# A change to a kernel

A Trainium2 kernel in raw Bass. Each change is traced through the code before it is run; then its result is given, and at the end why.

## The inputs

From the reference program:

~~~python
D_MODEL = 1024
BATCH = 1
SEQ = 512
DEPTH = 1
GRID_W = 64
CTX_LEN = 256
N_MOD = 6
DIFF_HEADS = 4
DIFF_DH = 64
DIFF_VD = 2 * DIFF_DH
ATTN_WIDTH = DIFF_HEADS * DIFF_VD
HY_WIDTH = D_MODEL - ATTN_WIDTH
HY_ORDER = 2
HY_DIRS = 2
HY_EMB_DIM = 33
HY_BANDS = (HY_EMB_DIM - 1) // 2
HY_FILTER_ORDER = 64
HY_DECAY_TARGET = 1e-2
HY_FAST_DECAY_PCT = 0.3
HY_SLOW_DECAY_PCT = 1.5
Q_COLS = DIFF_HEADS * 2 * DIFF_DH
K_COLS = Q_COLS
V_COLS = ATTN_WIDTH
HY_COLS = (HY_ORDER + 1) * HY_WIDTH
IN_COLS = Q_COLS + K_COLS + V_COLS + HY_COLS
MIX_WIDTH = ATTN_WIDTH + HY_WIDTH
D_FF = 2816
SHORT_CONV = 3
ROPE_BASE = 10000.0
QBLOCK = 128
EPS = 1e-6
F32 = jnp.float32
MEM_LEN = 256
MIX_WIDTH_2 = D_MODEL
HGRN_WIDTH = MIX_WIDTH_2 // 2
MLSTM_WIDTH = MIX_WIDTH_2 - HGRN_WIDTH
HGRN_HEADS = 4
HGRN_HEAD_DIM = HGRN_WIDTH // HGRN_HEADS
MLSTM_HEADS = 4
MLSTM_HEAD_DIM = MLSTM_WIDTH // MLSTM_HEADS
CONV_WIDTH = 5
XATTN_HEADS = 4
XATTN_HEAD_DIM = D_MODEL // XATTN_HEADS
CHUNK = 64
def setup_inputs(seed=0):
    out = dict(first_inputs(seed))
    for name, value in second_inputs(seed + 1).items():
        if name != "x":
            out[name + "_2"] = value
    return out
def setup_inputs(seed=0):
    import zlib
    import numpy as np
    out = dict(_drawn_inputs(seed))
    spreads = {}
    factors = {'norm_mix': 8.0,
     'norm_ffn': 8.0,
     'lam_q1': 8.0,
     'lam_k1': 8.0,
     'lam_q2': 3.715,
     'lam_k2': 24.747,
     'subln': 8.0,
     'hy_conv_b': 8.0,
     'hy_freq': 8.0,
     'hy_norm': 8.0,
     'ffn_conv_b': 8.0,
     'norm_xattn_2': 8.0,
     'norm_mem_2': 7.825,
     'hgrn_norm_2': 2.779,
     'mlstm_conv_b_2': 8.0,
     'mlstm_norm_2': 3.15,
     'norm_mlp_2': 6.518}
    for name, (base, spread) in spreads.items():
        noise = np.random.default_rng([zlib.crc32(name.encode()), seed]).standard_normal(out[name].shape)
        drawn = base * np.exp(spread * noise) if base else spread * noise
        out[name] = __import__('jax').numpy.asarray(drawn.astype(out[name].dtype))
    for name, factor in factors.items():
        out[name] = (out[name] * factor).astype(out[name].dtype)
    return out
~~~

## The kernel

This version passes the check below. Parts that the changes do not touch are left out, as marked.

~~~python
import math
from contextlib import ExitStack
import concourse.bass as bass
from concourse import mybir
import numpy as np
F32 = mybir.dt.float32
I32 = mybir.dt.int32
ALU = mybir.AluOpType
ACT = mybir.ActivationFunctionType
AX = mybir.AxisListType.X
P = 128
D = 1024
L = 512
CTX = 256
MEM = 256
KD = D // P
NT = L // P
HEADS = 4
DH = 64
KEYS = CTX + L
FFT = KEYS // P
# ... lines 22 to 41 left out
PCOL = {}
# ... lines 43 to 47 left out
CCOL = {}
NCON = 0
# ... lines 50 to 55 stand in the diff
EARLY_MOD_AT = {"Kim_0_0": ["mod_0"], "Kim_0_3": ["mod_1"], "Kre_1_2": ["mod_2"], "Kim_1_1": ["mod_3"]}
MOD_AT = {at: [f"mod_{4 + n}"] for n, at in enumerate(
    [("Z", 0, 1), ("y", 0, 0), ("y", 0, 1), ("y", 0, 2), ("y", 0, 3), ("Z", 1, 1), ("Z", 1, 3), ("y", 1, 0)])}
def job_plan():
# ... lines 60 to 64 left out
        spectra += [f"Kre_{o}_{m}" for m in range(HC)] + [f"Kim_{o}_{m}" for m in range(HC)] + [f"Knyq_{o}"]
    for n in spectra:
# ... lines 67 to 73 stand in the diff
            j += [f"s_{n // NT}_{n % NT}_{m}_{e}" for m in (1, 0) for e in range(2)]
        if 2 <= n < HEADS * NT + 2:
            j += [f"wt_{(n - 2) // NT}_{(n - 2) % NT}_{e}" for e in range(2)]
        if n in HY_STEPS:
            j += [f"hy_{HY_STEPS.index(n)}"]
# ... lines 79 to 97 left out
    slabs2 = ["hi", "hg", "mq", "mk", "mv", "mo"]
    hg = hgrn_groups()
    for n, kind in enumerate(slabs2):
# ... lines 101 to 139 left out
    return {n: i for i, n in enumerate(j)}
def hgrn_groups():
# ... lines 142 to 146 left out
            out.append([f"lv_{h}_{bs}" for h in hs])
        out.append([f"lv_{h}_256" for h in hs] + [f"lv_{h}_512_{n}" for h in hs for n in range(2)])
# ... lines 149 to 155 stand in the diff
        a = FFH[0] // 2 * half
        s += [("up", n, f"up_{4 * n + 3}") for n in range(a, a + FFH[half] // 2)]
        s += [("down", n, f"down_{2 * n + 1}") for n in range(4 * half, 4 * half + 4)]
    s += [(f"in2", n, f"{k}_3") for n, k in enumerate(["hq", "ff", "fb", "hi", "hg", "mq", "mk", "mv", "mo"])]
    s += [("out2", n, f"out2_{4 * n + 3}") for n in range(2)]
    s += [("xk", n, f"xk_{4 * n + 3}") for n in range(2)] + [("xv", n, f"xv_{n}_1") for n in range(2)]
    s += [("xq", n, f"xq_{4 * n + 3}") for n in range(2)]
    s += [("xo", n, f"out3_{4 * n + 3}") for n in range(2)]
# ... lines 164 to 177 stand in the diff
    n += [(f"norm_o_{h}", 1) for h in range(HEADS)]
    n += [("norm_hy", HC)]
# ... lines 180 to 187 left out
def two_blocks(nc, io, out_dram):
# ... lines 189 to 194 left out
    with ExitStack() as ctx:
# ... lines 196 to 198 left out
        def sem(name):
            if name not in sems:
                sems[name] = ctx.enter_context(nc.semaphore(name))
            return sems[name]
# ... lines 203 to 206 left out
        arena = sb("arena", [P, TILES, 512])
# ... lines 208 to 227 left out
        def parts(name, a, n):
            return nc.alloc_sbuf_tensor_at(name, [P, n, 512], R32, offset=arena_at + 4 * 512 * a)[:]
        def tile(a):
            return arena[:, a, :]
# ... lines 232 to 241 left out
        Adft = words(0, 4 * 1024).rearrange("p (t f) -> p t f", t=NT)
# ... lines 243 to 254 left out
        hc = words(52, KD * CTX).rearrange("p (k t) -> p k t", k=KD)
# ... lines 256 to 262 left out
        mix = tiles(62, 8)
        hx1 = tiles(70, 8)
# ... lines 265 to 273 left out
        abuf = [words(8 + 3 * i, 2 * KEYS).rearrange("p (m t) -> p m t", m=2) for i in range(2)]
        obuf = tile(14)
        lam_in = words(80, 4 * DH).rearrange("p (a d) -> p a d", a=4)
# ... lines 277 to 282 stand in the diff
        ff_lo, ff_hi = parts("ff_lo", 16, FFH[0]), parts("ff_hi", 32, FFH[0])
        ffa = [tile(28 + n) for n in range(4)]
        hx = tiles(0, 8)
        hx_hi = parts("hx_hi", 62, 8)
        hx_lo = []
        for a, k in ((40, 4), (78, 2), (82, 2)):
            p_ = parts(f"hx_lo_{a}", a, k)
            hx_lo += [p_[:, n, :] for n in range(k)]
        W_hi_in2 = [parts(f"weights_hi_in2_{a}", a, 8).rearrange("p a c -> p (a c)") for a in (46, 54)]
# ... lines 292 to 298 left out
        mix2 = tiles(50, 8)
# ... lines 300 to 312 left out
        mix2_lo, mix2_hi = parts("mix2_lo", 50, 8), parts("mix2_hi", 42, 8)
        memT, hm, kmem = (words(a, KD * MEM).rearrange("p (k t) -> p k t", k=KD) for a in (16, 20, 28))
        hm_lo, hm_hi = (parts(n, a, 4).rearrange("p a c -> p (a c)").rearrange("p (k t) -> p k t", k=KD)
# ... lines 316 to 320 left out
        ao_lo, ao_hi = parts("ao_lo", 24, 8), parts("ao_hi", 16, 8)
        sq_lo, sq_hi = parts("sq_lo", 16, MH), parts("sq_hi", 32, MH)
# ... lines 323 to 332 left out
        def done(eng, name):
            eng.wait_ge(psum_full, jobs[name] + 1)
# ... lines 335 to 342 left out
        def loaded(eng, name):
            eng.wait_ge(sem("ld_" + name), 16)
        w_hi, w_lo = sem("w_hi"), sem("w_lo")
        x_hi, x_lo = sem("x_hi"), sem("x_lo")
        def slab_halves(kind, n):
            words_ = FFH[n // 4] * 256 if kind == "down" else 4096
# ... lines 349 to 354 stand in the diff
        sq_list = [(name, k, n) for name, (first, n) in norms.items() for k in range(n)]
        sq_count, c_ = [], {True: 0, False: 0}
# ... lines 357 to 369 left out
        def _(sp):
            def load(dst, src, name):
                sp.dma_start(dst, src).then_inc(sem("ld_" + name), 16)
            load(par[:], io["params"], "par")
            load(tile(60)[0:33, :], io["pos"], "pos")
            load(w123[0:64, 0:192], io["hy_w123"], "w123")
            load(con[:], io["consts"], "con")
            load(xin, io["xT"].rearrange("(k p) t -> p k t", p=P), "x")
            load(w4[0:64, :], io["hy_w4"], "w4")
            load(delta, io["delta"].partition_broadcast(P), "delta")
            def slot_free(s):
                if s >= 2:
                    done(sp, slab_list[s - 2][2])
# ... lines 383 to 393 left out
            load(Adft, io["dft"].rearrange("(t p) f -> p t f", p=P), "dft")
            slab("mod", 1, io["w_mod"], 512)
            load(lam_in, io["lam"].partition_broadcast(P).rearrange("p (a d) -> p a d", a=4), "lam")
            load(ctxT, io["ctxT"].rearrange("(k p) t -> p k t", p=P), "ctx")
            load(tiles(82, 2), io["rope"].rearrange("(a p) t -> p a t", p=P), "rope")
# ... lines 399 to 403 left out
            for n in range(3):
                slab("hy", n, io["w_in"], 1536 + 512 * n)
# ... lines 406 to 457 left out
            for k in range(KD):
                sp.wait_ge(normed, first + k + 1)
                sp.dma_start(out_dram[P * k:P * k + P, :], hx[:, k, :]).then_inc(sem("stored"), 16)
            sp.wait_ge(sem("stored"), 16 * KD)
        @block.tensor
        def _(pe):
            mm = nc.tensor.matmul
# ... lines 465 to 476 left out
            def landed(kind, n):
                s = slabs[kind, n][0]
                pe.wait_ge(w_landed[s % 2], 32 * (s // 2 + 1))
                return W[:, s % 2, :].rearrange("p (k c) -> p k c", k=KD)
# ... lines 481 to 495 left out
            def product(name, w, m, rhs, width=L, kk=KD):
                ps = begin(name)
                for k in range(kk):
                    ins = mm(ps[:, 0:width], w[:, k, P * m:P * m + P], rhs[:, k, 0:width], start=k == 0, stop=k == kk - 1)
                end(ins)
            def split_slab(kind, n):
                pe.wait_ge(w_lo, 2 * split_no[kind, n] + 2)
                s, _, end_ = slab_halves(kind, n)[1]
                k = end_ // 256 if kind == "down" else KD
                return [w[:, 0:end_].rearrange("p (k c) -> p k c", k=k) for w in (high(kind, n), W_lo[:, s, :])]
            def mm3(ps, lh, ll, rh, rl, start, stop):
                mm(ps, lh, rh, start=start, stop=False)
                mm(ps, lh, rl, start=False, stop=False)
                return mm(ps, ll, rh, start=False, stop=stop)
            seen_parts = [0]
            def operand(name, k):
                if name == "ao":
                    evicted(pe, f"xo_{k // 2}_{k % 2}")
                    return
                n = operand_no[name, k] + 1 - (KD if name == "mlp" else 0)
                if n > seen_parts[0]:
                    seen_parts[0] = n
                    pe.wait_ge(x_lo, n)
            def split_product(name, w, m, op, x2, width=L, order=range(KD)):
                ps = begin(name)
                c = slice(P * m, P * m + P)
                for n, k in enumerate(order):
                    operand(op, k)
                    ins = mm3(ps[:, 0:width], w[0][:, k, c], w[1][:, k, c], x2[0][:, k, 0:width], x2[1][:, k, 0:width],
                              n == 0, n == KD - 1)
                end(ins)
# ... lines 527 to 539 left out
            def first_products(kind, op, x2, width=L, middle=None, at=KD):
                w = split_slab(kind, 0)
                hi, lo = (lambda k, m, w_=w_: w_[:, k, P * m:P * m + P] for w_ in w)
                together([open_bank(f"{kind}_{m}") for m in range(4)], hi, lo, x2,
                         lambda k: pe.wait_ge(x_hi, operand_no[op, k] + 1), lambda k: operand(op, k), end, middle, at, width)
            def modulation(s):
                pe.wait_ge(sem("mod_summed"), s + 1)
                ps = begin(f"mod_{s}")
                for c in range(conditions(s)):
                    for m in range(4):
                        ins = mm(ps[:, 2 * m + c:2 * m + c + 1], mod_sums(s)[c][:, P * m:P * m + P], ones[:, 0:1], start=True, stop=True)
                end(ins)
            pe.wait_ge(sem("ones_ready"), 1)
            loaded(pe, "pos")
            loaded(pe, "w123")
            ps = begin("h1")
            end(mm(ps[0:64, :], w123[0:33, 0:64], posT[0:33, :], start=True, stop=True))
            for n in (1, 2):
                pe.wait_ge(sem("sin_done"), n)
                ps = begin(f"h{n + 1}")
                end(mm(ps[0:64, :], w123[0:64, 64 * n:64 * n + 64], hT[n - 1][0:64, :], start=True, stop=True))
            norm_sum("norm_x")
            pe.wait_ge(sem("sin_done"), 3)
            loaded(pe, "w4")
            for o in range(2):
                for t in range(NT):
                    for d in range(2):
                        ps = begin(f"h4_{o}_{t}_{d}")
                        end(mm(ps[:], hT[2][0:64, P * t:P * t + P], w4[0:64, 512 * (2 * o + d):512 * (2 * o + d) + 512],
                               start=True, stop=True))
            loaded(pe, "dft")
            for o in range(2):
# ... lines 572 to 575 left out
                for c, src in (("Kre", Psum_f[o]), ("Kim", Diff_f[o])):
                    for m in range(HC):
                        ps = begin(f"{c}_{o}_{m}")
                        f0 = (512 if c == "Kim" else 0) + P * m
                        for t in range(NT):
                            ins = mm(ps[:], Adft[:, t, f0:f0 + P], src[:, t, :], start=t == 0, stop=t == NT - 1)
# ... lines 582 to 584 left out
                for t in range(NT):
                    ins = mm(ps[0:1, :], Adft[:, t, 512:513], Psum_f[o][:, t, :], start=t == 0, stop=t == NT - 1)
                end(ins)
            norm_sum("norm_ctx", CTX)
            w = landed("k", 0)
            loaded(pe, "con")
            banks = [open_bank(f"k_{m}") for m in range(HEADS)]
            for k in range(KD):
                pe.wait_ge(sem("shifted"), k + 1)
                for m, ps in enumerate(banks):
                    ins = mm(ps[:], w[:, k, P * m:P * m + P], hx1[:, k, :], start=k == 0, stop=k == KD - 1)
                    if k == KD - 1:
                        end(ins)
            pe.wait_ge(sem("shifted"), 2 * KD)
            for m in range(HEADS):
                product(f"kc_{m}", w, m, hc, CTX)
            def rotate(c):
                for m in range(HEADS):
                    evicted(pe, f"{c}_{m}")
# ... lines 604 to 619 stand in the diff
                for n in range(2):
                    ps = begin(f"wt_{h}_{t}_{n}")
# ... lines 622 to 626 left out
            for m in range(HEADS):
                evicted(pe, f"kc_{m}")
            for n in range(HEADS * NT + 3):
                if n < HEADS * NT:
                    h, t = divmod(n, NT)
                    for m in (1, 0):
                        for e in range(2):
                            ps = begin(f"s_{h}_{t}_{m}_{e}")
                            end(mm(ps[:, 0:384], qT[64 * m:64 * m + 64, h, P * t:P * t + P],
                                   kall[64 * m:64 * m + 64, h, 384 * e:384 * e + 384], start=True, stop=True))
                if 2 <= n < HEADS * NT + 2:
# ... lines 638 to 643 stand in the diff
                if n >= 2 and (n - 2) % NT == NT - 1:
                    h = (n - 2) // NT
# ... lines 646 to 648 left out
                    for t in range(FFT):
                        evicted(pe, f"v_{t}")
                    ps = begin(f"o_{h}")
                    for j in range(FFT):
                        ins = mm(ps[:], vall[:, j, P * h:P * h + P], wT[j // 3][:, j % 3, :], start=j == 0, stop=j == FFT - 1)
# ... lines 654 to 656 left out
            for o in range(2):
                for c in range(HC):
                    if o == 0:
                        evicted(pe, f"hy_{c}")
                    else:
                        pe.wait_ge(sem("z_done"), c + 1)
                for t in range(NT):
                    ps = begin(f"zt_{o}_{t}")
                    for c in range(HC):
                        ins = nc.tensor.transpose(ps[:, P * c:P * c + P], u[:, c, P * t:P * t + P], ident)
# ... lines 667 to 672 stand in the diff
                        for t in range(NT):
                            ins = mm(ps[:], Adft[:, t, f0 + P * m:f0 + P * m + P], zt[:, t, :], start=t == 0, stop=t == NT - 1)
# ... lines 675 to 677 left out
                loaded(pe, "idft")
                for c in range(HC):
                    ps = begin(f"y_{o}_{c}")
                    for n, f in enumerate([0, 4, 1, 5, 2, 6, 3, 7]):
                        pe.wait_ge(sem("y_ready"), 8 * o + n + 1)
                        ins = mm(ps[:], Y[:, f, P * c:P * c + P], Bdft[:, f, :], start=n == 0, stop=n == 7)
# ... lines 684 to 689 left out
            first_products("out", "mix", (mix_hi, mix_lo), middle=lambda: norm_sum("norm_hy"), at=4)
            w = split_slab("out", 1)
            for m in range(4):
                split_product(f"out_{4 + m}", w, m, "mix", (mix_hi, mix_lo))
            norm_sum("norm_ffn")
            def up_jobs(half, u_, i, first=False):
                n0 = FFH[0] // 2 * half
                s, j0 = slabs["up", n0][0] + u_, jobs[f"up_{4 * n0}"]
                pe.wait_ge(w_lo, 2 * (split_no["up", n0] + u_ + 1) + 4 * i)
                wh, wl = (w[:, s % 2, :].rearrange("p (k a c) -> p k a c", k=KD, a=2) for w in (W_hi, W_lo))
                if u_ == 0:
# ... lines 701 to 703 left out
                    hi, lo = (lambda k, m, w_=w_: w_[:, k, m % 2, P * (m // 2):P * (m // 2) + P] for w_ in (wh, wl))
                    together([PS[n % 8] for n in js], hi, lo, (xn_hi, xn_lo), lambda k: pe.wait_ge(x_hi, operand_no["ffn", k] + 1),
                             lambda k: pe.wait_ge(x_lo, operand_no["ffn", k] + 1), lambda ins: ins.then_inc(psum_full, 1))
                    return
                for c in range(2):
                    for a in range(2):
                        n = j0 + 4 * u_ + 2 * c + a
                        pe.wait_ge(psum_free[n % 8], n // 8 + i)
                        for k in range(KD):
                            ins = mm3(PS[n % 8][:], wh[:, k, a, P * c:P * c + P], wl[:, k, a, P * c:P * c + P],
                                      xn_hi[:, k, :], xn_lo[:, k, :], k == 0, k == KD - 1)
                        ins.then_inc(psum_full, 1)
            def second_half_product(kind, n, kk, hi, lo, ready):
                w = split_slab(kind, n)
                for c in range(2):
                    ps = begin(f"{kind}_{2 * n + c}")
                    for k in range(kk):
                        if n % 4 == 0 and c == 0:
                            ready(k)
                        ins = mm3(ps[:], w[0][:, k, P * c:P * c + P], w[1][:, k, P * c:P * c + P], hi[:, k, :], lo[:, k, :],
                                  k == 0, k == kk - 1)
                    end(ins)
            for half in range(2):
# ... lines 727 to 733 left out
                for n in range(4 * half, 4 * half + 4):
                    second_half_product("down", n, FFH[half], ff_hi, ff_lo,
# ... lines 736 to 742 left out
            for k in range(KD):
                pe.wait_ge(x_hi, operand_no["hx", k] + 1)
# ... lines 745 to 833 left out
            for h in range(HEADS):
# ... lines 835 to 843 left out
                for d, c in enumerate("fb"):
                    order = range(NT) if d == 0 else range(NT - 1, -1, -1)
                    for kind in ("num", "den"):
                        ps = begin(f"{kind}_{h}_{c}")
                        for n, j in enumerate(order):
# ... lines 849 to 852 left out
                            lo, hi = (P * j, L) if d == 0 else (0, P * j + P)
                            lhs = Vm[:, j, P * h:P * h + P] if kind == "num" else ones[:]
# ... lines 855 to 922 left out
            with pe.Fori(0, MQ) as q:
                for n in range(4):
# ... lines 925 to 928 left out
                    if n == 0:
                        for j in js:
                            pe.wait_ge(psum_free[j % 8], j // 8 + 2 * q)
                        hi, lo = (lambda k, m, w_=w_: w_[:, k, P * m:P * m + P] for w_ in (wh, wl))
                        together([PS[j % 8] for j in js], hi, lo, (xn_hi, xn_lo), lambda k: pe.wait_ge(x_hi, operand_no["mlp", k] + 1),
                                 lambda k: pe.wait_ge(x_lo, operand_no["mlp", k] + 1 - KD), lambda ins: ins.then_inc(psum_full, 1))
# ... lines 935 to 948 left out
        def _(act):
# ... lines 950 to 955 left out
            def split_w(kind, n):
                s = slabs[kind, n][0]
                act.wait_ge(w_landed[s % 2], 32 * (s // 2 + 1))
                for s_, a, b in slab_halves(kind, n):
                    A(high(kind, n)[:, a:b], W[:, s_, a:b], ACT.Copy).then_inc(w_hi, 1)
            def split_x(dst, src, bias=None):
                f = ACT.Copy if bias is None else ACT.Identity
                A(dst, src, f, **({} if bias is None else {"bias": bias})).then_inc(x_hi, 1)
            def norm_squares(name, src, width=L, before=None):
# ... lines 965 to 968 left out
                for k in range(n):
                    i = first + k
                    if i >= 2:
                        pname, pk, pn = sq_list[i - 2]
                        if pk == pn - 1:
                            done(act, pname)
# ... lines 975 to 993 left out
            def shift(name, chunk, which, dst):
                first, n = norms[name]
                for k in range(KD):
                    act.wait_ge(normed, first + k + 1)
                    A(dst(k), dst(k), ACT.Identity, bias=mod[:, 8 * chunk + k, which:which + 1]).then_inc(sem("shifted"), 1)
            loaded(act, "par")
            act.wait_ge(sem("ones_ready"), 1)
            A(silu[:].rearrange("p k c -> p (k c)"), pc("cc", 0, 16), ACT.Silu).then_inc(sem("silu_ready"), 1)
            for n in range(3):
                if n == 2:
                    loaded(act, "x")
# ... lines 1005 to 1009 left out
            loaded(act, "delta")
            loaded(act, "con")
# ... lines 1012 to 1032 left out
            A(lam[:, 0:2], lam[:, 0:2], ACT.Exp).then_inc(sem("lam_exp"), 1)
            loaded(act, "ctx")
            norm_squares("norm_ctx", lambda k: ctxT[:, k, :], CTX)
# ... lines 1036 to 1041 stand in the diff
                    if n:
                        act.wait_ge(sem("rope_done"), m + 1)
                    free(A(raw[:, m, :], ps[:], ACT.Copy), f"{c}_{m}")
# ... lines 1045 to 1052 stand in the diff
                ps = full(act, f"hy_{m}")
                A(u[:, m, :], ps[:], ACT.Identity, scale=pc("hy_conv_w", 12 + m), bias=pc("hy_conv_b", m)).then_inc(sem("hy_mid"), 1)
            def weights_out(h, t):
                for n in range(2):
                    if h:
                        done(act, f"o_{h - 1}")
                    copy(wT[n][:, :, P * t:P * t + P], f"wt_{h}_{t}_{n}",
# ... lines 1060 to 1065 stand in the diff
                st = stat[:, n % 2, :]
                for m in (1, 0):
                    if m == 0 and n >= 2:
                        done(act, f"wt_{(n - 2) // NT}_{(n - 2) % NT}_1")
# ... lines 1070 to 1089 left out
            for o in range(2):
                for t in range(NT):
                    if o:
                        done(act, "Zim_0_3")
                    copy(zt[:, t, :], f"zt_{o}_{t}", PS[jobs[f"zt_{o}_{t}"] % 8][:])
                if o == 0:
                    for h in range(HEADS):
                        act.wait_ge(normed, sum(norms[f"norm_o_{h}"]))
                        split_x(mix_hi[:, h, :], mix[:, h, :])
            done(act, "Zim_1_3")
            split_w("out", 0)
            norm_stat("norm_hy", lambda k: u[:, k, :], features=HW, before=lambda k: act.wait_ge(sem("z_done"), HC + k + 1))
            first, n = norms["norm_hy"]
            for k in range(n):
                act.wait_ge(normed, first + k + 1)
                split_x(mix_hi[:, 4 + k, :], mix[:, 4 + k, :])
            split_w("out", 1)
            split_w("up", 0)
            norm_stat("norm_ffn", lambda k: x[:, k, :], before=lambda k: evicted(act, f"out_{k}"))
            first, n = norms["norm_ffn"]
            for k in range(n):
                act.wait_ge(normed, first + k + 1)
                split_x(xn_hi[:, k, :], xn[:, k, :], mod[:, 24 + k, 0:1])
            def gelu_tiles(half, i, u_, following):
# ... lines 1114 to 1116 left out
                if following is None:
                    s = slabs["up", n0][0] + u_ + 1
# ... lines 1119 to 1121 left out
                elif following:
                    split_w(*following)
# ... lines 1124 to 1148 left out
                    gelu_tiles(half, 2, u_, None if u_ < last - 1 else ("down", 4 * half))
# ... lines 1150 to 1224 left out
            for n, kind in enumerate(["hi", "hg", "mq", "mk", "mv", "mo"]):
# ... lines 1226 to 1234 left out
                if kind in ("mq", "mk"):
                    if kind == "mq":
                        for m in range(HC):
                            evicted(act, f"hg_{m}")
                            A(mix2[:, m, :], mix2[:, m, :], ACT.Silu).then_inc(sem("gate_ready"), 1)
# ... lines 1240 to 1273 left out
            def decay(h, d, c):
# ... lines 1275 to 1290 left out
                for n, j in enumerate(order[:-1]):
                    lo, hi = (P * j + P, L) if d == 0 else (0, P * j)
# ... lines 1293 to 1301 left out
            for h in range(HEADS):
                for d, c in enumerate("fb"):
                    decay(h, d, c)
                if h == 0:
                    for m in range(HC):
                        evicted(act, f"mo_{m}")
                        A(mix2[:, 4 + m, :], mix2[:, 4 + m, :], ACT.Sigmoid).then_inc(sem("gate_ready"), 1)
# ... lines 1309 to 1413 left out
        def _(dve):
# ... lines 1415 to 1429 left out
            def split_w(kind, n):
                no = split_no[kind, n]
                for i, (s, a, b) in enumerate(slab_halves(kind, n)):
                    dve.wait_ge(w_hi, 2 * no + i + 1)
                    V.tensor_tensor(W_lo[:, s, a:b], W[:, s, a:b], high(kind, n)[:, a:b].bitcast(F32), ALU.subtract).then_inc(w_lo, 1)
            def split_x(name, k, lo, value, hi, shift=None):
                dve.wait_ge(x_hi, operand_no[name, k] + 1)
                if shift is None:
                    ins = V.tensor_tensor(lo, value, hi.bitcast(F32), ALU.subtract)
                else:
                    ins = V.scalar_tensor_tensor(lo, value, shift, hi.bitcast(F32), ALU.add, ALU.subtract)
                return ins.then_inc(x_lo, 1)
# ... lines 1442 to 1460 left out
            def mod_products(s):
                n = slabs["mod", s][0]
                dve.wait_ge(w_landed[n % 2], 32 * (n // 2 + 1))
                if s >= 2:
                    done(dve, f"mod_{s - 2}")
                w = W[:, n % 2, :].rearrange("p (k c) -> p k c", k=KD)
                accs = mod_sums(s)
                for k in range(KD):
                    for c, acc in enumerate(accs):
# ... lines 1470 to 1472 left out
                        else:
                            ins = V.scalar_tensor_tensor(acc, w[:, k, :], g, acc, ALU.mult, ALU.add)
# ... lines 1475 to 1479 left out
            def mod_column(s):
# ... lines 1481 to 1483 left out
                free(V.tensor_tensor(mod[:, 4 * s:4 * s + 4, 0:n], ps[:, 0:8].rearrange("p (m c) -> p m c", c=2)[:, :, 0:n], b, ALU.add), f"mod_{s}")
            for n in range(3):
                sine_argument(n)
            for o in range(2):
                for t in range(NT):
# ... lines 1489 to 1502 left out
                    V.tensor_tensor(pf, pf, hb, ALU.add).then_inc(sem("filter_ready"), 1)
                    dve.wait_ge(sem("filter_ready"), NT * o + t + 1)
            loaded(dve, "lam")
            link(V.tensor_tensor(lam_prod, lam_in[:, 0:4:2, :], lam_in[:, 1:4:2, :], ALU.mult))
            V.tensor_reduce(lam[:, 0:2], lam_prod, AX, ALU.add).then_inc(sem("lam_sum"), 1)
# ... lines 1508 to 1516 left out
            link(V.scalar_tensor_tensor(gain_x[:], mod[:, 8:16, 0], 1.0, pc("norm_mix", 0, 8), ALU.add, ALU.mult))
            link(V.scalar_tensor_tensor(gain_c[:], mod[:, 8:16, 1], 1.0, pc("norm_mix", 0, 8), ALU.add, ALU.mult))
            normalise("norm_x", lambda k: xin[:, k, :], lambda k: gain_x[:, k:k + 1], lambda k: hx1[:, k, :])
            done(dve, "Knyq_1")
            normalise("norm_ctx", lambda k: ctxT[:, k, :], lambda k: gain_c[:, k:k + 1], lambda k: hc[:, k, :], CTX)
            dve.wait_ge(sem("lam_exp"), 1)
            link(V.tensor_tensor(lam[:, 3:4], lam[:, 1:2], lam[:, 0:1], ALU.subtract))
# ... lines 1524 to 1529 stand in the diff
                    V.tensor_tensor(rot_a[:, m, :], raw[:, m, :], cos, ALU.mult).then_inc(sem("rope_a"), 1)
                    ps = full(dve, f"{c}rot_{m}")
                    free(V.tensor_tensor(rot_b[:, m, :], ps[:], sin, ALU.mult), f"{c}rot_{m}")
                    dve.wait_ge(sem("rope_a"), n + m + 1)
# ... lines 1534 to 1540 stand in the diff
                dve.wait_ge(sem("hy_mid"), m + 1)
                ps = full(dve, f"hy_{m}")
                w = [pc("hy_conv_w", 12 * i + m) for i in (0, 2)]
                link(V.scalar_tensor_tensor(u[:, m, 1:L], ps[:, 0:L - 1], w[0], u[:, m, 1:L], ALU.mult, ALU.add))
                free(V.scalar_tensor_tensor(u[:, m, 0:L - 1], ps[:, 1:L], w[1], u[:, m, 0:L - 1], ALU.mult, ALU.add), f"hy_{m}")
            def combine(h, t):
# ... lines 1547 to 1551 left out
                link(V.tensor_tensor(st[:, 12:14], st[:, 8:12:2], st[:, 9:12:2], ALU.add))
# ... lines 1553 to 1556 left out
                V.scalar_tensor_tensor(w, abuf[n % 2][:, 1, :], st[:, 14:15], w, ALU.mult, ALU.add).then_inc(sem("w_ready"), 1)
# ... lines 1558 to 1569 left out
            def head_norm(h):
                normalise(f"norm_o_{h}", lambda k: obuf, lambda k: subln[:], lambda k: mix[:, h, :])
            def head_split(h):
                split_x("mix", h, mix_lo[:, h, :], mix[:, h, :], mix_hi[:, h, :])
# ... lines 1574 to 1583 left out
            for m in range(3 * HC):
                evicted(dve, f"hy_{m}")
            dve.wait_ge(sem("kim0"), 2)
            for o in range(2):
                if o:
                    done(dve, "y_0_3")
                mod_products(4 if o == 0 else 9)
                for m in range(HC):
# ... lines 1592 to 1608 left out
                    V.tensor_tensor(Y[:, 4 + m, :], Y[:, 4 + m, :], hyt[1], ALU.add).then_inc(sem("y_ready"), 1)
# ... lines 1610 to 1646 left out
            def gate_tiles(half, i, u_, following):
# ... lines 1648 to 1658 left out
                for n in (2 * u_, 2 * u_ + 1):
# ... lines 1660 to 1666 left out
                    V.scalar_tensor_tensor(f[:, 1:L], PS[ja % 8][:, 0:L - 1], w(0), f[:, 1:L], ALU.mult, ALU.add).then_inc(sem("ff_tap"), 1)
                    dve.wait_ge(sem("ff_tap"), t0 + n + 1 + 4 * i)
                    V.scalar_tensor_tensor(f[:, 0:L - 1], PS[ja % 8][:, 1:L], w(2 * FK), f[:, 0:L - 1], ALU.mult, ALU.add).then_inc(psum_free[ja % 8], 1)
# ... lines 1670 to 1672 left out
                for n in (2 * u_, 2 * u_ + 1):
                    f = ffa[n % 4]
                    dve.wait_ge(sem("ff_hi"), t0 + n + 1 + 4 * i)
                    lo, hi = (v[:, bass.ds(n + 4 * i, 1), :].rearrange("p a t -> p (a t)") if dyn else v[:, n + 4 * i, :]
                              for v in (ff_lo, ff_hi))
                    V.tensor_tensor(lo, f, hi.bitcast(F32), ALU.subtract).then_inc(sem("ff_lo"), 1)
# ... lines 1679 to 1696 left out
                    gate_tiles(half, 2, u_, None if u_ < last - 1 else ("down", 4 * half))
# ... lines 1698 to 1709 left out
            for d, (lf, kk, C) in enumerate(((lff, kf, Fc), (lfb, kb, Gc))):
                for m in range(HC):
# ... lines 1712 to 1717 left out
                    V.tensor_tensor_scan(C[:, c], reset, lf[:, c], 0.0, ALU.mult, ALU.add).then_inc(sem("lf_ready"), 1)
# ... lines 1719 to 1753 left out
            def exponents(hp, lev):
# ... lines 1755 to 1758 left out
                if lev == 0:
                    c = slice(1024 * hp, 1024 * hp + 1024)
                    V.tensor_tensor(A_, kf[:, c], kb[:, c], ALU.add).then_inc(sem("A_ready"), 1)
# ... lines 1762 to 1798 left out
            def projection_out(kind, m):
# ... lines 1800 to 1803 left out
                if kind in ("mq", "mk"):
# ... lines 1805 to 1810 left out
                    for i in (0, 1, 3, 4):
                        s_ = i - 2
                        lo, hi = max(0, -s_), L - max(0, s_)
# ... lines 1814 to 1817 left out
            def head_out(h):
# ... lines 1819 to 1822 left out
                V.tensor_tensor(mix2[:, h, :], b, mix2[:, h, :], ALU.mult).then_inc(normed, 1)
# ... lines 1824 to 1857 left out
            V.tensor_tensor(m_g[0:64, :], m_F[0:64, :], m_R[0:64, :], ALU.add).then_inc(sem("gate_m"), 1)
# ... lines 1859 to 1865 left out
            def head_scores(h, d, c):
                if h:
                    done(dve, f"den_{h - 1}_{c}")
                for n, j in enumerate(range(NT) if d == 0 else range(NT - 1, -1, -1)):
                    lo, hi = (P * j, L) if d == 0 else (0, P * j + P)
# ... lines 1871 to 1894 left out
            def lstm_out(h):
# ... lines 1896 to 1898 left out
                V.tensor_tensor(mix2[:, 4 + h, :], m_h, mix2[:, 4 + h, :], ALU.mult).then_inc(normed, 1)
                dve.wait_ge(normed, sum(norms[f"norm_mo_{h}"]))
            for h in range(HEADS):
# ... lines 1902 to 1907 left out
                V.tensor_tensor(m_h, m_h, m_t, ALU.add).then_inc(sem("mh_ready"), 1)
# ... lines 1909 to 1939 left out
            def heads_low(h):
                for e in range(2):
                    ps = full(dve, f"xo_{h}_{e}")
                    k = 2 * h + e
                    dve.wait_ge(x_hi, operand_no["ao", k] + 1)
# ... lines 1945 to 1953 left out
            for n in range(XH * NT):
# ... lines 1955 to 1962 left out
                if n in (XO_SPLIT_0, XO_SPLIT_1):
                    split_w("xo", int(n == XO_SPLIT_1))
            heads_low(XH - 1)
            residual("out3", [0, 1, 2, 3, 4, 5])
            split_w("mup", 0)
# ... lines 1968 to 1971 left out
            for k in range(KD):
                split_x("mlp", k, xn_lo[:, k, :], xn[:, k, :], xn_hi[:, k, :])
            s0, j0, w0 = slabs["mup", 0][0], jobs["mup_0"], split_no["mup", 0]
            def mlp_part(q, last):
                for n in range(4):
# ... lines 1977 to 1979 left out
                    if not (last and n == 3):
                        s = s0 + n + 1
                        for e, (a, b) in enumerate(((0, 2048), (2048, 4096))):
# ... lines 1983 to 1996 left out
            def part_out(q, m):
                j = j0 + MH + m
                dve.wait_ge(psum_full, j + 1 + 16 * q)
                V.tensor_tensor(x[:, m, :], PS[j % 8][:], x[:, m, :], ALU.add).then_inc(psum_free[j % 8], 1)
# ... lines 2001 to 2005 left out
            normalise("norm_fin", lambda k: x[:, k, :], lambda k: pc("norm_final_2", k), lambda k: hx[:, k, :])
        @block.gpsimd
        def _(pool):
            G = nc.gpsimd
            G.memset(eps[:], EPS)
            G.memset(ones[:], 1.0).then_inc(sem("ones_ready"), 1)
            def load(dst, src, name):
                pool.dma_start(dst, src).then_inc(sem("ld_" + name), 16)
            def add_squares(name, width=L):
                first, n = norms[name]
                acc = tile(norm_acc[name])[:, 0:width]
                for k in range(1, n - 1):
                    i = first + k
                    pool.wait_ge(sq_ready, i + 1)
# ... lines 2020 to 2025 stand in the diff
            def split_half(kind, n, e):
                s, a, b = slab_halves(kind, n)[e]
                pool.wait_ge(w_hi, 2 * split_no[kind, n] + e + 1)
                G.tensor_tensor(W_lo[:, s, a:b], W[:, s, a:b], W_hi[:, s, a:b].bitcast(F32), ALU.subtract).then_inc(w_lo, 1)
            for e in range(2):
                split_half("out", 0, e)
            done(pool, "y_1_3")
            load(x, io["xT"].rearrange("(k p) t -> p k t", p=P), "x2")
            add_squares("norm_hy")
            add_squares("norm_ffn")
            for m in range(KD):
                done(pool, f"out_{m}")
            G.memset(wgate, 0.0).then_inc(sem("wgate_zero"), 1)
# ... lines 2039 to 2044 left out
            done(pool, "ff_3")
            load(masks_f, io["masks"].rearrange("p (n t) -> p n t", t=P), "masks")
            done(pool, "fb_3")
            load(tiles(82, 2), io["bias_rows"].partition_broadcast(P).rearrange("p (a t) -> p a t", a=2), "bias_rows")
# ... lines 2049 to 2051 left out
            for hp, lev in steps:
                n = steps.index((hp, lev))
                q_ = q2[:, 1024 * hp:1024 * hp + 1024]
                B_ = AB[n % 2][1]
                if lev == 0:
                    G.tensor_copy(pool_note[:], eps[:]).then_inc(sem("B_ready"), 1)
                else:
                    pool.wait_ge(sem("decay_B"), n - hp)
                    G.tensor_tensor(B_, B_, q_, ALU.mult).then_inc(sem("B_ready"), 1)
            done(pool, "ho_3")
            load(tri, io["tri"].rearrange("p (d t) -> p d t", d=2), "tri")
            loaded(pool, "tri")
            for h in range(HEADS):
                for d in range(2):
                    for n, j in enumerate(range(NT) if d == 0 else range(NT - 1, -1, -1)):
# ... lines 2067 to 2070 left out
                        G.tensor_tensor(mD["fb"[d]][n][:, P * j:P * j + P], m_diag[d][:, P * n:P * n + P], tri[:, d, :],
                                        ALU.mult).then_inc(sem("D_masked"), 1)
                if h >= 2:
                    split_half("out2", 0, h - 2)
            done(pool, "norm_mo_3")
            load(memT, io["memT"].rearrange("(k p) t -> p k t", p=P), "mem")
# ... lines 2077 to 2082 left out
def shape_constants():
# ... lines 2084 to 2116 left out
    dft = np.concatenate([np.cos(arg), im], axis=1).astype(f32)
# ... lines 2118 to 2123 left out
def kernel(**inputs):
# ... lines 2125 to 2128 left out
    def put(name, cols, rows=P):
        lo, hi = PCOL[name]
# ... lines 2131 to 2140 left out
    lo = PCOL["gate_b"][0]
# ... lines 2142 to 2158 left out
    io = {n: nc.dram_tensor("in_" + n, v.shape, mybir.dt.from_np(v.dtype), kind="ExternalInput").ap() for n, v in arrays.items()}
# ... lines 2160 to 2163 left out
~~~

## The check

Each version is built for the chip and then run in the instruction-level simulator with its race detector on. The run must end, and the outputs must be finite and agree with the reference within bounds. A version can fail by a data race, a semaphore race, a deadlock, NaN or inf, wrong values, a read of memory that it has not written, or a refusal by the build. The simulator fills memory that was never written with NaN and refuses most reads of bytes that still belong to an earlier tile.

## Change 1, to the kernel above

~~~diff
--- before.py
+++ after.py
@@ -50,6 +50,7 @@
 for _n, _w in CONSTS:
     CCOL[_n] = (NCON, NCON + _w)
     NCON += _w
+V_ORDER = [2, 3, 4, 5, 0, 1]
 HY_STEPS = [n for n in range(HEADS * NT) if n % NT != 2]
 XQ_STEPS = [3, 5, 8, 10]
 XO_SPLIT_0, XO_SPLIT_1 = 6, 15
@@ -67,7 +68,7 @@
         j += [n] + EARLY_MOD_AT.get(n, [])
     j += ["norm_ctx"]
     j += [f"k_{m}" for m in range(HEADS)] + [f"kc_{m}" for m in range(HEADS)] + [f"krot_{m}" for m in range(HEADS)]
-    j += [f"v_{t}" for t in range(FFT)]
+    j += [f"v_{t}" for t in V_ORDER]
     j += [f"q_{m}" for m in range(HEADS)] + [f"qrot_{m}" for m in range(HEADS)]
     for n in range(HEADS * NT + 3):
         if n < HEADS * NT:
@@ -149,7 +150,7 @@
     return out
 def slab_plan():
     s = [(f"mod", n, f"mod_{n}") for n in range(4)]
-    s += [("k", 0, "kc_3"), ("v", 0, "v_5"), ("q", 0, "q_3")] + [("hy", n, f"hy_{4 * n + 3}") for n in range(3)]
+    s += [("k", 0, "kc_3"), ("v", 0, f"v_{V_ORDER[-1]}"), ("q", 0, "q_3")] + [("hy", n, f"hy_{4 * n + 3}") for n in range(3)]
     s += [("mod", n, f"mod_{n}") for n in range(4, 12)]
     s += [("out", n, f"out_{4 * n + 3}") for n in range(2)]
     for half in range(2):
@@ -164,14 +165,14 @@
     for q in range(MQ):
         s += [(kind, n, f"{kind}_{4 * n + 3}") for kind in ("mup", "mdown") for n in (2 * q, 2 * q + 1)]
     return {(k, n): (i, last) for i, (k, n, last) in enumerate(s)}, [x for x in s]
-SPLIT_KINDS = ("out", "up", "down", "out2", "xk", "xv", "xq", "xo", "mup", "mdown")
+SPLIT_KINDS = ("v", "q", "out", "up", "down", "out2", "xk", "xv", "xq", "xo", "mup", "mdown")
 FB_SPLIT = 1
 IN2_SPLIT = 3
 def split_plan(slab_list):
     return {k: i for i, k in enumerate([(k, n) for k, n, _ in slab_list
                                         if k in SPLIT_KINDS or (k == "in2" and n < IN2_SPLIT)])}
 def operand_plan():
-    rest = [(n, k) for n in ("mix", "ffn", "hx", "mix2", "mem", "xa", "ao", "mlp") for k in range(KD)]
+    rest = [(n, k) for n in ("hx1", "hc", "mix", "ffn", "hx", "mix2", "mem", "xa", "ao", "mlp") for k in range(KD)]
     return {k: i for i, k in enumerate(rest)}
 def norm_plan():
     n = [("norm_x", KD), ("norm_ctx", KD)]
@@ -277,6 +278,11 @@
         lam_prod = words(81, 2 * DH).rearrange("p (a d) -> p a d", a=2)
         x = tiles(70, 8)
         W_hi = parts("weights_hi", 0, 16).rearrange("p (s a) c -> p s (a c)", s=2)
+        W_hi_in = {"v": parts("weights_hi_v", 0, 8).rearrange("p a c -> p (a c)"),
+                   "q": parts("weights_hi_q", 62, 8).rearrange("p a c -> p (a c)")}
+        hx1_lo, hx1_hi = parts("hx1_lo", 70, 8), parts("hx1_hi", 8, 8)
+        hc_lo, hc_hi = (parts(n, a, 4).rearrange("p a c -> p (a c)").rearrange("p (k t) -> p k t", k=KD)
+                        for n, a in (("hc_lo", 52), ("hc_hi", 78)))
         mix_lo, mix_hi = parts("mix_lo", 62, 8), parts("mix_hi", 46, 8)
         xn, xn_lo, xn_hi = tiles(48, 8), parts("xn_lo", 48, 8), parts("xn_hi", 58, 8)
         xq_in, xq_lo, xq_hi = tiles(58, 8), parts("xq_lo", 58, 8), parts("xq_hi", 48, 8)
@@ -349,6 +355,8 @@
             s = slabs[kind, n][0] % 2
             return [(s, 0, words_ // 2), (s, words_ // 2, words_)]
         def high(kind, n):
+            if kind in W_hi_in:
+                return W_hi_in[kind]
             return W_hi_in2[n % 2] if kind == "in2" else W_hi[:, slabs[kind, n][0] % 2, :]
         norm_acc = {"norm_hy": 60, "norm_ffn": 80, "norm_mid": 80, "norm_mem": 83, "norm_xa": 83, "norm_mlp": 83, "norm_fin": 83}
         norm_names = list(norms)
@@ -604,16 +612,17 @@
                     ps = begin(f"{c}rot_{m}")
                     end(mm(ps[:], cc("swap"), raw[:, m, :], start=True, stop=True))
             rotate("k")
-            w = landed("v", 0)
-            for t in range(FFT):
+            w = split_slab("v", 0)
+            for t in V_ORDER:
                 ps = begin(f"v_{t}")
+                op, hi, lo, a = ("hc", hc_hi, hc_lo, P * t) if t < 2 else ("hx1", hx1_hi, hx1_lo, P * (t - 2))
                 for k in range(KD):
-                    lhs = hc[:, k, P * t:P * t + P] if t < 2 else hx1[:, k, P * (t - 2):P * (t - 2) + P]
-                    ins = mm(ps[:], lhs, w[:, k, :], start=k == 0, stop=k == KD - 1)
+                    operand(op, k)
+                    ins = mm3(ps[:], hi[:, k, a:a + P], lo[:, k, a:a + P], w[0][:, k, :], w[1][:, k, :], k == 0, k == KD - 1)
                 end(ins)
-            w = landed("q", 0)
+            w = split_slab("q", 0)
             for m in range(HEADS):
-                product(f"q_{m}", w, m, hx1)
+                split_product(f"q_{m}", w, m, "hx1", (hx1_hi, hx1_lo))
             rotate("q")
             def weights_T(h, t):
                 pe.wait_ge(sem("w_ready"), NT * h + t + 1)
@@ -638,6 +647,8 @@
                     weights_T(*divmod(n - 2, NT))
                 if n in HY_STEPS:
                     m = HY_STEPS.index(n)
+                    if m == 0:
+                        pe.wait_ge(sem("hx1_whole"), KD)
                     if m % 4 == 0:
                         w_hy = landed("hy", m // 4)
                     product(f"hy_{m}", w_hy, m % 4, hx1)
@@ -667,6 +678,7 @@
                     end(ins)
                 for t in range(NT):
                     evicted(pe, f"zt_{o}_{t}")
+                loaded(pe, "dft_again")
                 for m in range(HC):
                     for c, f0 in (("Zre", 0), ("Zim", 512)):
                         ps = begin(f"{c}_{o}_{m}")
@@ -1036,6 +1048,11 @@
             shift("norm_x", 0, 0, lambda k: hx1[:, k, :])
             norm_factor("norm_ctx", CTX)
             shift("norm_ctx", 0, 1, lambda k: hc[:, k, :])
+            split_w("v", 0)
+            for n, (hi, whole) in enumerate(((hx1_hi, hx1), (hc_hi, hc))):
+                for k in range(KD):
+                    act.wait_ge(sem("shifted"), KD * n + k + 1)
+                    split_x(hi[:, k, :], whole[:, k, :])
             def heads_out(c, n):
                 for m in range(HEADS):
                     ps = full(act, f"{c}_{m}")
@@ -1045,8 +1062,10 @@
             heads_out("k", 0)
             for m in range(HEADS):
                 copy(kall[:, m, 0:CTX], f"kc_{m}", PS[jobs[f"kc_{m}"] % 8][:, 0:CTX])
-            for t in range(FFT):
+            for n, t in enumerate(V_ORDER):
                 copy(vall[:, t, :], f"v_{t}", PS[jobs[f"v_{t}"] % 8][:])
+                if n == 1:
+                    split_w("q", 0)
             heads_out("q", 1)
             act.wait_ge(sem("rope_done"), 2 * HEADS)
             def hyena_mid(m):
@@ -1060,6 +1079,8 @@
                          PS[jobs[f"wt_{h}_{t}_{n}"] % 8][:, 0:384].rearrange("p (j t) -> p j t", j=3))
             def attention_exp(n):
                 h, t = divmod(n, NT)
+                if n == 0:
+                    act.wait_ge(sem("hx1_whole"), KD)
                 act.wait_ge(sem("smax"), n + 1)
                 if n >= 2:
                     act.wait_ge(sem("w_ready"), n - 1)
@@ -1524,6 +1545,10 @@
             link(V.tensor_scalar(lam[:, 2:3], lam[:, 3:4], -LAM_INIT, None, ALU.add))
             link(V.tensor_scalar(subln[:], pc("subln"), 1.0 - LAM_INIT, None, ALU.mult))
             loaded(dve, "rope")
+            split_w("v", 0)
+            done(dve, f"k_{HEADS - 1}")
+            for k in range(KD):
+                split_x("hx1", k, hx1_lo[:, k, :], hx1[:, k, :], hx1_hi[:, k, :])
             def rope(c, dst, n):
                 for m in range(HEADS):
                     evicted(dve, f"{c}_{m}")
@@ -1534,7 +1559,11 @@
                     evicted(dve, f"{c}rot_{m}")
                     V.tensor_tensor(dst(m), rot_a[:, m, :], rot_b[:, m, :], ALU.add).then_inc(sem("rope_done"), 1)
             rope("k", lambda m: kall[:, m, CTX:KEYS], 0)
-            done(dve, "v_5")
+            done(dve, f"kc_{HEADS - 1}")
+            for k in range(KD):
+                split_x("hc", k, hc_lo[:, k, :], hc[:, k, :], hc_hi[:, k, :])
+            split_w("q", 0)
+            done(dve, f"v_{V_ORDER[-1]}")
             dve.wait_ge(sem("rope_done"), HEADS)
             rope("q", lambda m: qT[:, m, :], HEADS)
             def hyena_taps(m):
@@ -2020,6 +2049,10 @@
                     if k > 1:
                         pool.wait_ge(sq_added, sq_count[i] - 1)
                     G.tensor_tensor(acc, acc, sq[i % 2][:, 0:width], ALU.add).then_inc(sq_added, 1)
+            done(pool, f"q_{HEADS - 1}")
+            for k in range(KD):
+                G.tensor_tensor(hx1[:, k, :], hx1[:, k, :], tile(8 + k), ALU.add).then_inc(sem("hx1_whole"), 1)
+            load(Adft, io["dft"].rearrange("(t p) f -> p t f", p=P), "dft_again")
             done(pool, "o_3")
             pool.wait_ge(normed, sum(norms["norm_o_3"]))
             load(Bdft, io["idft"].rearrange("(f p) t -> p f t", p=P), "idft")
~~~

### Trace

1. The diff, in order.
 - `V_ORDER = [2,3,4,5,0,1]` reorders the six v jobs and names the v slab's last job.
 - `SPLIT_KINDS` gains v and q. `operand_plan` gains hx1 and hc in front.
 - New views: `W_hi_in` v at tiles 0-7 and q at 62-69; `hx1_lo` 70-77, `hx1_hi` 8-15, `hc_lo` 52-55, `hc_hi` 78-81. `high` has a new branch.
 - PE: v and q become three-term products; waits on `hx1_whole` and `dft_again`.
 - Act: splits of v, hx1, hc and q; a `hx1_whole` wait in `attention_exp`.
 - DVE: low parts of v, hx1, hc and q; the `v_5` wait is renamed.
 - Pool: hx1 is rebuilt and the DFT matrix reloaded.

2. Slab numbers. The list is mod 0..3 (0-3), k 4, v 5, q 6, hy 7-9, mod 10-17, out 18. So v is in slot 1 and q in slot 0. Act waits `w_landed[1]` at 32*3 = 96 for v and `w_landed[0]` at 128 for q. Slab 7 overwrites slot 1 only after `slab_list[5][2]`, now `v_1`, the true last v job. Slab 8 waits for `q_3`. The in-place low parts are therefore not overwritten early.

3. Split numbers. v is 0, q is 1, out 0 is 2. Act increments `w_hi` twice for v (1,2), twice for q (3,4), then for out (5,6). DVE waits 1,2 and 3,4; Pool's `split_half("out", 0, e)` waits 2*2+e+1 = 5,6. PE waits `w_lo` at 2 for v and 4 for q. Can Pool's out increments of `w_lo` mix with DVE's for q? Pool starts after `w_hi` 5, which Act gives after `done(act, "Zim_1_3")`, far behind q on PE, and q needed `w_lo` 4. They are ordered.

4. Operand numbers. hx1 is 0..7, hc 8..15, mix starts at 16. Act issues `split_x` hx1 then hc, so `x_hi` reaches 8 and then 16. DVE follows the same order on `x_lo`. For `v_2`, k=0, `operand` waits 1; k=7 waits 8. `v_0` waits 9..16. For q, `seen_parts` is 16, so no wait is needed. Later uses take `operand_no`, and the mlp offset of KD comes from the ao parts and is unchanged by a prefix.

5. Is Adft still needed when Act writes tiles 0-7? `split_w("v", 0)` follows `shift("norm_ctx", ...)`, which needs `normed` from DVE's norm_ctx normalise, placed after `done(dve, "Knyq_1")`. Every spectrum matmul has ended by then. The next Adft readers are the Z products. Pool reloads after `done(pool, "q_3")`. The last v product precedes q_3, and the Trainium skill's TensorE page says matmuls complete in program order. DVE's reads of the high v half precede `w_lo`, which PE waited on. PE has `loaded(pe, "dft_again")` before Zre in both orders; the semaphore stays at 16.

6. `hx1_hi`, tiles 8-15. The filter operands that might be there are finished by the norm_ctx point. The next printed users are `abuf` (8-13) and `obuf` (14). Act writes `abuf` first in `attention_exp(0)`, after `hx1_whole` 8. Pool increments that on each of eight adds, and each reads `tile(8 + k)` first. For k=0 the add reads tiles 70 and 8 and writes 70; for k=7 it reads 77 and 15. DVE touches `abuf` or `obuf` only after the exps. This closes.

7. `hx1` in place. DVE writes `hx1_lo` after `done(dve, "k_3")` and `x_hi` k+1, so neither PE's full-precision k product nor Act's read is overtaken. The Act split waits `shifted` k+1, its own earlier write. Pool adds only after q_3, the last low-part reader. PE waits `hx1_whole` 8 before `hy_0`, and later hy jobs are behind it on the same queue. Could hi plus lo be the wrong value? It is the value split, up to the rounding of the small low part.

8. `hc`. Its low part is written after `done(dve, "kc_3")`, the last whole reader. `hc_hi` takes tiles 78-81, where `lam_in` (80) and `lam_prod` (81) lay. DVE reads both before `lam_sum`, and all of that precedes its norm_ctx normalise; Act's hc shift comes later still. For k, 256 columns: `v_0` takes 0:128, `v_1` 128:256, both inside the view.

9. `W_hi_in["q"]`, tiles 62-69. Printed later user: `mix`, first written by head_norm(0), after o_0 and so after q_3. What else shares 62-69 may be in left-out lines; nothing printed shows a clash.

10. Deadlock by queue. Act: split v needs slab 5, freed by mod_3 inside the spectra. PE k and kc need `shifted`, slab k, `con` and free banks, none of the new parts. DVE: w_hi 2, then k_3, x_hi 8, then rope k. Act evicts k and kc. DVE splits hc, then waits `w_hi` 3 for q. Act gives it after v_2 and v_3 are copied; those need only `w_lo` 2 and `x_lo` 8, already given. Slab 6 needs kc_3. v_0 and v_1 need `x_lo` 16, given before DVE's q split. Then `done(dve, "v_1")` and rope q. Pool waits only for q_3. No cycle.

11. PSUM. `v_2` now takes the bank that `v_0` took; Act copies in the same `V_ORDER`, six jobs as before. `vall[:, t, :]` keeps its index, and o_h waits for all six evictions. `mm3` starts at k=0's first term and stops at k=7's last, with 512 columns, one bank. DVE's old wait for the last v job is renamed to `v_1`.

12. Legality. High views are [P, 4096] or [P, 8, 256] after rearranging, and `hx1_hi` is [P, 8, 512]; stationary slices are 128 columns. Pool uses only SBUF operands. The DMA from Pool repeats the uncast SP copy. The highs are written in the parts' dtype by Act and the lows by DVE, as mix is.

13. No printed fault was met. The riskiest new access is Pool's reload of tiles 0-7 over the high half of v, closed by `done(pool, "q_3")` and PE's `dft_again` wait. What remains is the unseen occupancy of tiles 15, 62-69 and 78-79. The forecast is a pass.

Verdict before the run: it passes the check (chance of passing: 73 in 100).

### Result

The version read memory that it had not written, or went out of bounds.

~~~text
RuntimeError: Attempt to read data for sbuf tensor arena (id: 8) accessed memory that's potentially conflicting with
  - hx1_lo_53 (line 230, 
~~~

## Trying a fix

The message says that a read through `arena` met bytes belonging to `hx1_lo_53`; its reader's line is cut off. DVE's `split_x("hx1", ...)` writes tiles 70-77 through the separate tensor `hx1_lo`. After `q_3`, the change's Pool line reads `hx1[:, k, :]`, an `arena` view, before writing that tile. It is the first printed `arena` read of those tiles after the split; the PE's hy product waits for `hx1_whole`. Order is sound, but the tensor named is wrong. The same line reads `tile(8 + k)`, bytes that Act wrote through `hx1_hi`, so it repeats the slip. The repair must read both parts through the tensors that wrote them, as float32, as `split_half` does with `W_hi`. The output must stay `hx1`, so that the hy product again reads bytes written through `arena`.

~~~diff
--- before.py
+++ after.py
@@ -2052,5 +2052,5 @@
             done(pool, f"q_{HEADS - 1}")
             for k in range(KD):
-                G.tensor_tensor(hx1[:, k, :], hx1[:, k, :], tile(8 + k), ALU.add).then_inc(sem("hx1_whole"), 1)
+                G.tensor_tensor(hx1[:, k, :], hx1_lo[:, k, :].bitcast(F32), hx1_hi[:, k, :].bitcast(F32), ALU.add).then_inc(sem("hx1_whole"), 1)
             load(Adft, io["dft"].rearrange("(t p) f -> p t f", p=P), "dft_again")
             done(pool, "o_3")
~~~

Both inputs now name the tensors through which their bytes were written, and the output hands tiles 70-77 back to `arena` before `hy_0`. Addresses, counts and waits stay the same, and each add still reads and writes the same bytes. Writing over one input in place matches the low-part splits. The remaining risk is a later clash in left-out uses of tiles 15, 62-69 or 78-81, or around the DFT reload, hidden by the first fault. A pass is likely. Chance of passing: 82 in 100.

The patched version passed the check.

The run confirms that reading both parts by their writers' names passes the check; nothing was run on a chip. Addresses, 4-byte width, waits and the sum are as in the failing version, so the patch only quiets the check while the program does the same as before. It gives up no overlap and no part of the change. Both inputs changed together, so the `hx1_hi` half was not tested alone.

## Why change 1 failed

The deciding rule is the check's stated refusal of a read of bytes that still belong to another tile, and it goes by the name that last wrote them. Before the change `hx1` was written and read through `arena` alone. Only the checker objects: `done(pool, "q_3")` follows products that waited on `x_lo`.

The trace in hindsight. The forecast was wrong. Step 6 went wrong: it noted that each add "reads `tile(8 + k)` first", and that k=0 "reads tiles 70 and 8 and writes 70", then closed on order and placement alone. Tile numbers were taken as enough to identify the data. Step 7 likewise called the rebuild safe from the waits, and step 12 checked Pool's operands only for lying in SBUF.

The missing check was to set the last writer's name beside each Pool input. `parts` calls `nc.alloc_sbuf_tensor_at`, while `def tile(a)` returns `arena[:, a, :]`, and both are printed. The passing code already reads highs by their own name, as in `W_hi[:, s, a:b].bitcast(F32)` and `hi.bitcast(F32)`.

Step 13's "No printed fault was met" was false. It then named the DFT reload as the riskiest access, although it only overwrites bytes; the add is the new read across names. The slab, split and operand numbers in steps 2 to 4 recount correctly.

To carry over. When a change reads data from overlaid SBUF tensors, compare the tensor name of every input with the name its bytes were last written under, as well as the tile number and the waits.
